# A change to a kernel

A Trainium2 kernel in raw Bass. Each change is traced through the code before it is run; then its result is given, and at the end why.

## The inputs

From the reference program:

~~~python
D_MODEL = 1024
BATCH = 1
SEQ = 256
DEPTH = 2
HEAD_DIM = 64
N_HEADS = D_MODEL // HEAD_DIM
N_HEADS_A = N_HEADS // 4
N_HEADS_B = N_HEADS // 4
N_HEADS_C = N_HEADS - N_HEADS_A - N_HEADS_B
WIDTH_A = N_HEADS_A * HEAD_DIM
WIDTH_B = N_HEADS_B * HEAD_DIM
WIDTH_C = N_HEADS_C * HEAD_DIM
DIFF_DIM = HEAD_DIM // 2
ROPE_THETA = 500000.0
ROPE_FRACTION = 4
Q_BLOCK = 128
MOBA_BLOCK = 256
MOBA_TOPK = 3
MOBA_Q_CHUNK = 32
DILATED_PATTERNS = ((128, 1), (512, 4), (2048, 16))
SW_BLOCK = 128
D_FF = ((8 * D_MODEL // 3 + 255) // 256) * 256
CONV_WIDTH = 3
EPS = 1e-6
NEG_INF = -1e30
DEPTH_2 = 1
SSM_WIDTH = D_MODEL // 2
SSM_GROUP = 16
SSM_GROUPS = SSM_WIDTH // SSM_GROUP
SSM_STATE = 64
DT_MIN = 1e-3
DT_MAX = 1e-1
ATTN_HEADS = 8
ATTN_KV_HEADS = 2
ATTN_WIDTH = ATTN_HEADS * HEAD_DIM
IDX_HEADS = 8
IDX_DIM = 32
TOPK_MAX = 256
ROPE_THETA_2 = 10000.0
NEG_BIG = -1e30
PEER_HEADS = 8
PEER_KEYS = 128
PEER_EXPERTS = PEER_KEYS * PEER_KEYS
PEER_KEY_DIM = 128
PEER_TOPK = 16
def setup_inputs(seed=0):
    out = dict(first_inputs(seed))
    for name, value in second_inputs(seed + 1).items():
        if name != "x":
            out[name + "_2"] = value
    return out
def setup_inputs(seed=0):
    import zlib
    import numpy as np
    out = dict(_drawn_inputs(seed))
    spreads = {}
    factors = {'a_re_2': 200.0,
     'norm_f_g_2': 22.961,
     'a_im_2': 32.4,
     'log_dt_2': 34.992,
     'b_re_2': 35.432,
     'b_im_2': 35.992,
     'c_re_2': 38.952,
     'c_im_2': 38.976}
    for name, (base, spread) in spreads.items():
        noise = np.random.default_rng([zlib.crc32(name.encode()), seed]).standard_normal(out[name].shape)
        drawn = base * np.exp(spread * noise) if base else spread * noise
        out[name] = __import__('jax').numpy.asarray(drawn.astype(out[name].dtype))
    for name, factor in factors.items():
        out[name] = (out[name] * factor).astype(out[name].dtype)
    return out
~~~

## The kernel

This version passes the check below. Parts that the changes do not touch are left out, as marked.

~~~python
import math
from contextlib import ExitStack
import numpy as np
import concourse.bass as bass
from concourse import mybir
F32 = mybir.dt.float32
F32R = mybir.dt.float32r
I32 = mybir.dt.int32
U32 = mybir.dt.uint32
BF16 = mybir.dt.bfloat16
ALU = mybir.AluOpType
ACTF = mybir.ActivationFunctionType
# ... lines 13 to 23 left out
NTILE = 22
LAM_INIT = [0.8 - 0.6 * math.exp(-0.3 * layer) for layer in range(DEPTH)]
K_ID, K_IOTA, K_MC, K_MD, K_CA, K_SA, K_CI, K_SI, K_INV, K_T = 0, 128, 256, 768, 1280, 1344, 1408, 1440, 1472, 1484
K_W = K_T + 256
# ... lines 28 to 33 left out
S_AIM = S_ARE + 16
S_W = S_AIM + 16
# ... lines 36 to 38 left out
    def up(self, *events):
        self.n += self.step
        for ev in events:
            self.values[ev] = self.n
        return self.sem
class Engine:
    def __init__(self, e, counting):
        self.e, self.counting, self.met = e, counting, {}
    def wait_ge(self, signal, *events):
        if not events:
            value = signal.n
        elif self.counting:
            value = 0
        else:
            value = max(signal.values[ev] for ev in events)
        if value > self.met.get(signal.name, 0):
            self.met[signal.name] = value
            self.e.wait_ge(signal.sem, value)
class Count:
    def then_inc(self, sem, n):
        return self
# ... lines 60 to 63 left out
    tensor_tensor_scan = tensor_tensor_reduce = copy_predicated = reciprocal = op
    max = max_index = match_replace = op
# ... lines 66 to 72 stand in the diff
            return where.enter_context(nc.sbuf_tensor(name, [128, n], dt))
        gcol_s = scoped(ctx, "gcol", 96)
        xs = scoped(ctx, "xs", 2048)
        ids = scoped(ctx, "ids", 128)
# ... lines 77 to 85 left out
        con_s = scoped(early, "con", 1664)
# ... lines 87 to 92 left out
        mix = scoped(sc_l, "mix", 2048)[:, :].rearrange("p (t d) -> p t d", t=2)
# ... lines 94 to 96 left out
        qkv = scoped(sc_a, "qkv", 6144)[:, :].rearrange("p (t n) -> p t n", t=2)
# ... lines 98 to 121 left out
        banks = [ctx.enter_context(nc.psum_tensor(f"bank{i}", [128, 512], F32)) for i in range(8)]
        def signal(name, step=1):
            return Signal(ctx.enter_context(nc.semaphore(name)), name, step)
# ... lines 125 to 133 stand in the diff
            first[name] = len(plan)
            plan.extend(units)
        def quarters(w, split=True):
# ... lines 137 to 143 stand in the diff
            stage(("wup", L), [(wup_d[L, f], 1024, True) for f in range(2 * NTILE)])
            stage(("wdown", L), [(wdown_d[L, f], 1024, True) for f in range(NTILE)])
        stage(("row", "g"), [(rows_d[4], 1024, False)])
# ... lines 147 to 164 left out
        n_units = len(plan)
        slot = [i % 6 if i < n_early else (i - n_early) % 4 for i in range(n_units)]
        held, halves_of, before, halved = [], [], {}, {}
# ... lines 168 to 180 left out
        J_GATE, N_GR = 59, 64
        normed = [first["wup", L] for L in range(DEPTH)] + [first["win", 1], first["wpq"]]
# ... lines 183 to 189 stand in the diff
                lower.append("d")
            elif i in (first["win", 1] + 1, first["win", 1] + 3):
                lower.append("d")
            elif any(u <= i < u + 4 for u in normed):
                lower.append("p")
            elif i >= first["ut"]:
                lower.append("dp"[i % 2])
            elif i >= first["wpq"]:
                lower.append("dp"[i % 2])
# ... lines 199 to 206 stand in the diff
                elif first["wdown", L] + 6 <= i < first["wdown", L] + NTILE:
                    lower.append("d")
# ... lines 209 to 236 left out
        def con(c, n):
            return con_s[:, c - 128:c - 128 + n]
        def sml(c, n):
            return sml_s[:, c:c + n]
# ... lines 241 to 246 stand in the diff
        maskC = con(K_MC, 512).rearrange("p (t k) -> p t k", t=2)
        maskD = con(K_MD, 512).rearrange("p (t k) -> p t k", t=2)
        pos_i = stat(2).bitcast(I32)
        neghalf = stat(8)
        ss, ms, rstd, rstg, sqg = stat(4), stat(2), stat(2), stat(2), stat(2)
# ... lines 252 to 357 left out
        S = RT(4096).rearrange("p (t n c) -> p t n c", t=2, n=16)
# ... lines 359 to 362 left out
        pos = RT(128).bitcast(U32).rearrange("p (h k) -> p h k", h=8)
# ... lines 364 to 380 left out
        bank_of = {}
        def ps(*item):
            return banks[bank_of[item]][:, :]
# ... lines 384 to 387 left out
        def quad(bank, n=4):
# ... lines 389 to 392 left out
        OUT_STEPS = [((34, ), ()), ((), ()), ((36, ), (38, )), ((40, ), (42, )), ((44, ), (46, )), ((), ()), ((), ()), ((), ())]
# ... lines 394 to 396 left out
        def sp(q):
# ... lines 398 to 405 left out
            for t in range(2):
                q.wait_ge(dve_out, ("fin", t))
                q.e.dma_start(out_d[tcols(t), :], x[:, t, :]).then_inc(out_sent.up(("out", t)), 16)
            q.wait_ge(out_sent, ("out", 0), ("out", 1))
        def pe(p):
            emptied = [None] * 8
            turn = [0]
            def rot(of=range(8)):
                turn[0] += 1
                return list(of)[turn[0] % len(of)]
            def claim(b):
                if emptied[b]:
                    p.wait_ge(emptied[b][0], *emptied[b][1:])
            def mm(out, pairs):
# ... lines 420 to 435 left out
            def turned(st, src, ncol, ts, after, of=range(8)):
                for t in ts:
                    for k0, n in parts(st, 0, ncol // 4):
                        b = rot(of)
                        claim(b)
                        p.wait_ge(*after(t, k0 // 4))
                        for k in range(n):
                            m = p.e.transpose(banks[b][:, k * 128:k * 128 + 128], src[:, t, (k0 + k) * 128:(k0 + k + 1) * 128], ids[:, :])
# ... lines 444 to 449 stand in the diff
                        b = rot()
                        claim(b)
                        p.wait_ge(dve_out, ("nrm", st, t))
                        for k in range(4):
                            m = p.e.transpose(banks[b][:, k * 128:k * 128 + 128], src[:, t, (4 * q + k) * 128:(4 * q + k + 1) * 128], ids[:, :])
                        m.then_inc(pe_out.up(("T", st, t, q)), 1)
                        bank_of["T", st, t, q] = b
                        emptied[b] = (dve_out if q else act_out, ("hT", st, t, q))
            def by_tokens(tag, units, n_slabs, cw, nu, kper, off, ready, empties, of=range(8), skew=(), between=None, at=(0, 1), whole=hTw):
                for n in range(n_slabs):
                    bs = [rot(of), rot(of)]
                    order = [(h, t) for h in range(nu) for t in range(2)]
                    if n in skew:
                        order.sort(key=lambda ht: ht[1])
                    for h, t in order:
                        i, b = units[n * nu + h], bs[t]
                        if n in skew[:1] and (h, t) == at and between:
                            between()
                        if t == 0:
                            unit(i)
                        if h == 0:
                            claim(b)
                        if plan[i][2]:
                            m = mm3(banks[b][:, 0:cw], [hT(("n",), off + h * kper + k, tcols(t)) for k in range(kper)],
                                    [unit_pair(i, k, kper, slice(0, cw)) for k in range(kper)], h == 0, h == nu - 1,
                                    lambda k: ready(t, h * kper + k))
                        else:
                            for k in range(kper):
                                ready(t, h * kper + k)
                                m = p.e.matmul(banks[b][:, 0:cw], whole[:, off + h * kper + k, tcols(t)], unit_whole(i, k, kper, slice(0, cw)),
                                               start=h == 0 and k == 0, stop=h == nu - 1 and k == kper - 1)
                        if h == nu - 1:
                            bank_of[tag, n, t] = b
                            emptied[b] = empties(n, t)
                            m.then_inc(pe_out.up(("mm", tag, n, t), ("used", i) if t else None), 1)
                        elif t:
                            m.then_inc(pe_out.up(("used", i)), 1)
                        if t:
                            yield
            def by_features(tag, u0, n_slabs, kt, c2, off, ready, empties):
                for n in range(n_slabs):
                    i = u0 + n
                    unit(i)
                    for c in range(c2):
# ... lines 494 to 504 left out
                        m.then_inc(pe_out.up(("mm", tag, c2 * n + c), ("used", i) if c == c2 - 1 else None), 1)
# ... lines 506 to 508 left out
            def ready_tokens(st):
                return lambda t, k: p.wait_ge(dve_out, ("hT", st, t, part_of(st, k)))
            def whole_at(st, t, q):
                p.wait_ge(dve_out if q else act_out, ("hT", st, t, q))
            def ready_whole(st):
                return lambda t, k: whole_at(st, t, k // 4)
            def ready_whole_both(st):
# ... lines 516 to 521 stand in the diff
                    claim(score_bank(i))
                    ready(i)
                for i in pair:
                    nk, qT, kT = maps[i][0:3]
                    b = score_bank(i)
                    mm(banks[b][:, 0:128 * nk], [(qT, kT)]).then_inc(pe_out.up(("sc", tag, i)), 1)
# ... lines 528 to 550 left out
            def kept_streaming(n, b):
                claim(b)
# ... lines 553 to 559 stand in the diff
                    p.wait_ge(dve_out, ("qkT", L, 4 * g))
                    p.wait_ge(act_out, ("qkT", L, 4 * g + 2))
                def v_ready(i):
                    n = (1, 2, 4, 5)[maps1[i][8]]
                    p.wait_ge(dve_out, ("ev", "win", L, n, 0))
                    p.wait_ge(act_out, ("ev", "win", L, n, 1))
                def qk_turned(js, of=(0, 1)):
                    for j in js:
                        b = rot(of)
                        claim(b)
                        p.wait_ge(pool_out if j // 4 else dve_out, ("rope", L, j // 4))
# ... lines 571 to 576 left out
                def out_turned(g, of):
                    b = rot(of)
                    claim(b)
                    p.wait_ge(dve_out, ("mix", L, g))
# ... lines 581 to 595 left out
                def out_unit(j, halves, between=()):
                    n, h = WOUT[j]
                    i = first["wout", L] + j
                    for t in halves:
# ... lines 600 to 606 left out
                        if h == 3:
                            bank_of[("wout", L), n, t] = b
                            emptied[b] = (dve_out, ("xa", L, t, n))
                            m.then_inc(pe_out.up(("mm", ("wout", L), n, t), ("used", i) if t else None), 1)
                        elif t:
                            m.then_inc(pe_out.up(("used", i)), 1)
                        if t == 0:
# ... lines 614 to 622 stand in the diff
                        slab_banks[:] = [5, 6]
                    qk_turned(QK_TURNS.get(k, ()), [turn_bank(c) for c in att_steps[k] if c] or (0, 1))
# ... lines 625 to 628 left out
                for j in range(6):
                    ahead, between = OUT_STEPS[j]
# ... lines 631 to 661 left out
                acc = [[rot() for _ in range(2)] for _ in range(2)]
                for f, t in down_order:
# ... lines 664 to 666 left out
                    for n in range(2):
                        b = acc[t][n]
                        if f == 0:
                            claim(b)
# ... lines 671 to 684 stand in the diff
            def input_unit(c, of):
                i, b = of_kind["u"][c], rot(of)
# ... lines 687 to 692 left out
                m.then_inc(pe_out.up(("mm", "u", c), ("used", i)), 1)
# ... lines 694 to 755 left out
            def index_scores(i):
                pair = (i, i + 1)
                at = [rot(side), rot(side)]
# ... lines 759 to 849 left out
            run(by_tokens("wout2", range(first["wout2"], n_units), 2, 512, 4, 2, 0, ready_tokens("me"), lambda n, t: (dve_out, ("xa", 2, t, n)), skew=(0, 1),
                          between=lambda: me_turned(1)))
            spare = rot()
# ... lines 853 to 922 left out
        def act(a):
            def load(out, src, sig, ev):
                a.e.dma_start(out, src).then_inc(sig.up(ev), 16)
            at = [0]
            def stream(i):
                stream_up_to(until[i])
            def stream_up_to(last):
                while at[0] <= last:
                    u = at[0]
                    at[0] += 1
                    if plan[u][2]:
                        a.wait_ge(slot_in[slot[u]], ("raw", u))
                        if halves_of[u] is not None:
                            a.wait_ge(pe_out, ("used", halves_of[u]))
                        a.e.activation(high_of(u), raw_of(u), ACTF.Copy).then_inc(act_hi.up(("hi", u)), 1)
            def do(out, src, f, ev, **kw):
                a.e.activation(out, src, f, **kw).then_inc(act_out.up(ev), 1)
            def squares(st, t, src, spare, n, *after):
                a.wait_ge(*after)
                do(spare, src, ACTF.Square, ("sq", st, t, n), scale=1.0 / 32, accum_out=ss[:, 2 * t + n:2 * t + n + 1])
            def half_squares(st, t, buf, n, *after):
                squares(st, t, x[:, t, 512 * n:512 * n + 512], buf[:, t, 512 * n:512 * n + 512], n, *after)
            def stream_to_norm(st, first_u, row, buf, ev):
# ... lines 946 to 955 left out
                turned(st, (1,), 2)
            def turned(st, ts, nq):
                for t in ts:
# ... lines 959 to 964 stand in the diff
                if held_by(maps, i) is not None:
# ... lines 966 to 968 left out
            def weights_copied(tag, maps, buf, c):
                if pair_of(maps, c) and c // 2 % 2:
                    a.wait_ge(pe_out, ("eT", tag, c))
# ... lines 972 to 987 stand in the diff
                        if j // 2 % 2:
                            a.wait_ge(pe_out, ("qkT", L, j))
                            do(qkT[:, j:j + 2, :], ps("qkT", L, j)[:, :].rearrange("p (s t) -> p s t", s=2), ACTF.Copy, ("qkT", L, j))
# ... lines 991 to 993 left out
                def att_step(c):
                    for i in pair_of(maps1, c):
                        exps(("a", L), maps1, att, i)
# ... lines 997 to 1006 stand in the diff
                        a.wait_ge(dve_out, "ra")
# ... lines 1008 to 1015 left out
                    if k == STATES[0] - 1 and L == 0:
                        a.wait_ge(sml_in, "sml")
# ... lines 1018 to 1023 left out
                for j in range(6):
# ... lines 1025 to 1027 left out
                    ahead, between = OUT_STEPS[j]
# ... lines 1029 to 1053 left out
                def y_high(f):
                    a.wait_ge(pool_out, ("ym", L, f))
# ... lines 1056 to 1060 left out
                for f in range(NTILE):
                    stream(first["wup", L] + 2 * f)
                    stream(first["wup", L] + 2 * f + 1)
                    if f >= 4:
                        a.wait_ge(pool_out, ("y", L, f - 4))
# ... lines 1066 to 1068 left out
                        do(cb[f % 4][half], ps("up", L, f)[:, 256 * half:256 * half + 256], ACTF.Identity, ("c", L, f, half), scale=col[:, 2:3], bias=col[:, 3:4])
# ... lines 1070 to 1075 left out
                for f, t in down_order:
                    if f == NTILE - 1 and L:
                        squares("g", t, x[:, t, :], hn2[:, t, :], 0, dve_out, ("xd", L, t, 1))
# ... lines 1079 to 1088 stand in the diff
                    stream(first["row", "g"])
            stream(first["row", "n", 2])
            a.wait_ge(pe_out, ("used", first["wdown", 1] + NTILE - 1))
            a.e.dma_start(ssb[:, 0:1024], wsm_d[:, 0:1024]).then_inc(wsb_in.up("wsb"), 16)
            a.e.dma_start(cw, wsm_d[:, 1024:2048]).then_inc(wsc_in.up("wsc"), 16)
            for t in range(2):
                a.wait_ge(pe_out, ("T", ("n", 2), t, 0))
                do(hTw[:, 0:4, tcols(t)], quad(ps("T", ("n", 2), t, 0)), ACTF.Copy, ("hT", ("n", 2), t, 0))
            def input_unit(c):
                a.wait_ge(pe_out, ("mm", "u", c))
# ... lines 1099 to 1104 left out
            def queries():
                for n in range(2):
                    for h in range(4):
                        if h == 3:
                            for t in range(2):
                                a.wait_ge(pe_out, ("mm", "wqkv", n, t))
                                do(proj[:, t, n * 512:(n + 1) * 512], ps("wqkv", n, t), ACTF.Copy, ("ev", "wqkv", n, t))
                        yield
            def index_queries():
                for t in range(2):
                    a.wait_ge(pe_out, ("mm", "wqk", 0, t))
                    do(proj[:, t, 1024:1064], ps("wqk", 0, t)[:, 0:40], ACTF.Copy, ("ev", "wqk", 0, t))
                yield
            def gates_projected():
                for n in range(4):
                    for h in range(4):
                        if h == 3:
                            for t in range(2):
                                tag = ("wga", n, t) if n < 3 else ("wga3", 0, t)
                                a.wait_ge(pe_out, ("mm", *tag))
                                do(gates[:, t, n * 512:(n + 1) * 512], ps(*tag), ACTF.Sigmoid if n < 3 else ACTF.Copy, ("ev", "wga", n, t))
# ... lines 1126 to 1197 left out
                    do(S[:, t, n:n + 4, :], quad(ps("S", t, n)), ACTF.Copy, ("S", t, n))
# ... lines 1199 to 1238 left out
        def dve(v):
            at = [0]
            def stream(i):
                stream_up_to(until[i])
            def stream_up_to(last):
                while at[0] <= last:
                    u = at[0]
                    at[0] += 1
                    if plan[u][2] and lower[u] == "d":
                        v.wait_ge(act_hi, ("hi", u))
                        v.e.tensor_tensor(low_of(u), raw_of(u), high_of(u).bitcast(F32), ALU.subtract).then_inc(dve_lo.up(("lo", u)), 1)
# ... lines 1250 to 1262 left out
            def copy(out, a, ev=None, alone=False):
                if not alone:
                    v.wait_ge(dve_out)
                v.e.tensor_copy(out, a).then_inc(dve_out.up(ev), 1)
# ... lines 1267 to 1272 left out
            def mean(st, t, halves=True):
                v.wait_ge(act_out, ("sq", st, t, 1 if halves else 0))
                if halves:
                    ts(ms[:, t:t + 1], ss[:, 2 * t + 1:2 * t + 2], ss[:, 2 * t:2 * t + 1], EPS, ALU.add, ALU.add, ("ms", st, t))
                else:
                    ts(ms[:, t:t + 1], ss[:, 2 * t:2 * t + 1], EPS, None, ALU.add, None, ("ms", st, t))
            def scale(st, t, buf, row):
                v.wait_ge(pool_out, ("rs", st, t))
                v.wait_ge(slot_in[slot[row]], ("raw", row))
                v.wait_ge(dve_out)
                for q in range(2):
                    half = slice(512 * q, 512 * q + 512)
                    v.e.scalar_tensor_tensor(buf[:, t, half], x[:, t, half], rstd[:, t:t + 1], raw_of(row)[:, half], ALU.mult, ALU.mult
                                             ).then_inc(dve_out.up(("nrm", st, t, q), ("used", row) if t and q else None), 1)
# ... lines 1287 to 1292 stand in the diff
                        halves_low(st, k, n, tcols(t), quad(ps("T", st, t, k), n), ("hTh", st, t, k), ("hT", st, t, k))
            def reduced(out, src, tmp, quarter, ev):
# ... lines 1295 to 1304 left out
            def opening():
                v.wait_ge(pos_in, "pos")
                v.wait_ge(con_in, "con")
# ... lines 1308 to 1313 left out
                v.wait_ge(sml_in, "sml")
# ... lines 1315 to 1400 left out
            def masked(tag, maps, buf, i):
                nk, mask, scale, b = maps[i][0], maps[i][4], maps[i][5], score_bank(i)
# ... lines 1403 to 1413 left out
            def to_norm(st, tag, first_u, row, buf, ev):
                def added(n, t):
                    v.wait_ge(pe_out, ("mm", tag, n, t))
# ... lines 1417 to 1430 left out
                scale(st, 1, buf, row)
                turned(st, (0,), 2, 1)
                turned(st, (1,), 2)
# ... lines 1434 to 1444 stand in the diff
                def difference(t):
# ... lines 1446 to 1462 left out
                    v.wait_ge(pool_out, ("rs", DIFF, L, t))
# ... lines 1464 to 1493 left out
                def added(t, n):
                    v.wait_ge(pe_out, ("mm", ("wout", L), n, t))
# ... lines 1496 to 1507 stand in the diff
                    stream(first["win", L] + k)
                    if L == 0 and k in STATES:
                        next(constants_, None)
                    if k == 3:
                        v.wait_ge(act_out, "cosP", ("ev", "win", L, 0, 1))
# ... lines 1513 to 1515 left out
                for j in range(6):
# ... lines 1517 to 1519 left out
                    ahead, between = OUT_STEPS[j]
# ... lines 1521 to 1552 left out
                        bank = ps("up", L, f)[:, 256 * half:256 * half + 256]
# ... lines 1554 to 1559 left out
                for f, t in down_order:
# ... lines 1561 to 1564 left out
                    if f == NTILE - 1:
# ... lines 1566 to 1568 left out
                        if L:
# ... lines 1570 to 1575 left out
                            v.wait_ge(pool_out, ("rs", "g", t))
# ... lines 1577 to 1579 left out
                            v.wait_ge(pool_out, ("rs", ("n", 2), t))
                            tt(sqg[:, t:t + 1], rstg[:, t:t + 1], rstd[:, t:t + 1], ALU.mult)
                            v.wait_ge(slot_in[slot[row2]], ("raw", row2))
                            v.wait_ge(dve_out)
# ... lines 1584 to 1594 stand in the diff
            for t in range(2):
                v.wait_ge(pe_out, ("T", ("n", 2), t, 1))
                copy(hTw[:, 4:8, tcols(t)], quad(ps("T", ("n", 2), t, 1)), ("hT", ("n", 2), t, 1), alone=True)
            krb = kr.unsqueeze(2).broadcast_to([128, 16, 32])
            kib = ki.unsqueeze(2).broadcast_to([128, 16, 32])
            v.wait_ge(wsb_in, "wsb")
# ... lines 1601 to 1606 left out
            v.wait_ge(wsc_in, "wsc")
# ... lines 1608 to 1721 left out
                    copy(S[:, t, n:n + 4, :], quad(ps("S", t, n)), ("S", t, n), alone=True)
# ... lines 1723 to 1825 left out
            for t in range(2):
# ... lines 1827 to 1832 left out
                v.wait_ge(pool_out, ("rs", "o", t))
                v.wait_ge(slot_in[slot[first["row", "o"]]], ("raw", first["row", "o"]))
                stt(x[:, t, :], x[:, t, :], rstd[:, t:t + 1], raw_of(first["row", "o"]), ALU.mult, ALU.mult, ("fin", t))
        def pool(g):
            at = [0]
            def stream(i):
                while at[0] <= until[i]:
                    u = at[0]
                    at[0] += 1
                    if plan[u][2] and lower[u] == "p":
                        g.wait_ge(act_hi, ("hi", u))
                        g.e.tensor_tensor(low_of(u), raw_of(u), high_of(u).bitcast(F32), ALU.subtract).then_inc(pool_lo.up(("lo", u)), 1)
            def tt(out, a, b, op, ev=None, alone=False):
                if not alone:
                    g.wait_ge(pool_out)
                g.e.tensor_tensor(out, a, b, op).then_inc(pool_out.up(ev), 1)
            def root(st, t):
                g.wait_ge(dve_out, ("ms", st, t))
                tt((rstg if st == "g" else rstd)[:, t:t + 1], ms[:, t:t + 1], neghalf[:, 0:1], ALU.pow, ("rs", st, t))
            def stream_to_norm(st, first_u, row):
                root(st, 0)
                g.wait_ge(dve_out, ("nrm", st, 0, 1))
                stream(first_u)
                root(st, 1)
                g.wait_ge(dve_out, ("nrm", st, 1, 1))
# ... lines 1858 to 1861 left out
            def rope(u, half, cos, sin, tmp, ev):
# ... lines 1863 to 1871 left out
                tt(ts4[3], x1, sb_, ALU.mult)
# ... lines 1873 to 1882 stand in the diff
                    if c - 3 in (11, 19):
                        t = (c - 14) // 8
                        g.wait_ge(dve_out, ("ms", DIFF, L, t))
                        tt(rlam[t], rlam[t], neghalf[:, 0:4], ALU.pow, ("rs", DIFF, L, t))
# ... lines 1887 to 1892 stand in the diff
                        rope(view[ROPES[k]], 8, cosp[:, :, 4:12], sinp[:, :, 4:12], spare, ("rope", L, ROPES[k]))
# ... lines 1894 to 1899 left out
                for t in range(2):
                    root(("f", L), t)
                    g.wait_ge(dve_out, ("nrm", ("f", L), t, 1))
# ... lines 1903 to 1917 left out
                for f, t in down_order:
                    if f == NTILE - 1:
                        if L:
                            root("g", t)
# ... lines 1922 to 1932 stand in the diff
                csb = cs.unsqueeze(1).broadcast_to([128, 2, 2, 256])
# ... lines 1934 to 1938 left out
                if n == 2 * N_ROPE + 1:
                    cosI = con(K_CI, 32).rearrange("p (t f) -> p t f", t=2)
                    sinI = con(K_SI, 32).rearrange("p (t f) -> p t f", t=2)
                    g.wait_ge(act_out, ("ev", "wqk", 0, 1))
# ... lines 1943 to 1964 left out
        for engine in (pe, sp, act, dve, pool):
# ... lines 1966 to 1997 left out
        for dim, kc, ks in ((64, K_CA, K_SA), (32, K_CI, K_SI)):
# ... lines 1999 to 2003 left out
    for rot, o in ((8, 0), (16, 4)):
# ... lines 2005 to 2008 left out
def slabs(w, width):
    d, n = w.shape
    return w.reshape(d // 128, 128, n // width, width).transpose(2, 1, 0, 3).reshape(n // width, 128, -1)
def feat(v):
    return v.reshape(-1, 128).T
def layout(i):
# ... lines 2015 to 2026 left out
    s[:, S_DSK:S_DSK + 4] = feat(np.asarray(i["d_skip_2"])[0])
    s[:, S_LDT:S_LDT + 16] = np.repeat(np.asarray(i["log_dt_2"])[0].reshape(16, 2), 64, axis=1).T
# ... lines 2029 to 2034 stand in the diff
    rows = np.concatenate([np.arange(s, s + 256) for s in (0, 512, 768, 256)])
    a["win"] = np.stack([slabs(w_in[l][:, cols], 512) for l in range(DEPTH)])
    a["wout"] = np.stack([slabs(np.asarray(i["w_out"])[l][rows], 512) for l in range(DEPTH)])
    up = np.asarray(i["w_up"]).reshape(DEPTH, 8, 128, 2, NTILE, 128)
# ... lines 2039 to 2064 left out
    u = np.asarray(i["peer_u_2"])[0].reshape(128, 128, 8, 128)
    a["ut"] = u.transpose(1, 3, 2, 0).reshape(128, 128, 1024)
# ... lines 2067 to 2073 stand in the diff
    from concourse.bass_utils import run_bass_kernel_spmd as _run
    nc = _bacc.Bacc("TRN2", target_bir_lowering=False, num_devices=1, dynamic_dma_scratch_size=1024)
    made = layout(inputs)
    arrays, args = {}, []
    for name in _ORDER:
        a = np.ascontiguousarray(made[name])
        arrays[f"in_{name}_dram"] = a
        args.append(nc.dram_tensor(f"in_{name}_dram", a.shape, mybir.dt.from_np(a.dtype), kind="ExternalInput").ap())
# ... lines 2082 to 2086 left out
~~~

## The check

Each version is built for the chip and then run in the instruction-level simulator with its race detector on. The run must end, and the outputs must be finite and agree with the reference within bounds. A version can fail by a data race, a semaphore race, a deadlock, NaN or inf, wrong values, a read of memory that it has not written, or a refusal by the build. The simulator fills memory that was never written with NaN and refuses most reads of bytes that still belong to an earlier tile. The race detector takes semaphore waits and drains, with what follows from them, as order. Queue order serves between TensorE's matmuls and transposes, except in the row-tile case below; on another engine it does not order a compute instruction's write after an earlier compute instruction's read, whatever the distance. It also counts as data races, when nothing orders them, two engines on one PSUM bank and 32-partition quadrant, reads included; two matmuls from different row tiles of one tiling mode into one bank and quadrant; and two Pool instructions in which different Q7 cores both read or both write the same 16 partitions, the cores being counted from each operand's start partition. A wait on an engine's compute instruction covers its earlier compute instructions. Most reads of SBUF or PSUM bytes last written under another tensor's name are refused, padding included.

## Change 1, to the kernel above

~~~diff
--- before.py
+++ after.py
@@ -66,7 +66,7 @@
 def tcols(t):
     return slice(t * 128, (t + 1) * 128)
 ALLC = slice(0, 256)
-def program(nc, x_d, pos_d, consts_d, smalls_d, win_d, wout_d, wup_d, wdown_d, rows_d, wu_d, wqkv_d, wqk_d, wga_d, wsm_d,
+def program(nc, x_d, pos_d, consts_d, smalls_d, gcol_d, win_d, wout_d, wup_d, wdown_d, rows_d, wu_d, wqkv_d, wqk_d, wga_d, wsm_d,
             wglu_d, wsu_d, wau_d, wout2_d, wpq_d, keys_d, ut_d, vt_d, out_d, spill_d):
     with ExitStack() as ctx:
         def scoped(where, name, n, dt=F32):
@@ -125,9 +125,9 @@
         pe_out, act_out, dve_out, pool_out = [signal(n) for n in ("pe_out", "act_out", "dve_out", "pool_out")]
         act_hi, dve_lo, pool_lo = [signal(n) for n in ("act_hi", "dve_lo", "pool_lo")]
         slot_in = [signal(f"slot{i}_in", 16) for i in range(6)]
-        x0_in, x1_in, pos_in, id_in, con_in, sml_in, wsb_in, wsc_in, out_sent, spilled, back_in = [
-            signal(n, 16) for n in ("x0_in", "x1_in", "pos_in", "id_in", "con_in", "sml_in", "wsb_in", "wsc_in", "out_sent", "spilled", "back_in")]
-        signals = [pe_out, act_out, dve_out, pool_out, act_hi, dve_lo, pool_lo, x0_in, x1_in, pos_in, id_in, con_in, sml_in, wsb_in, wsc_in,
+        x0_in, x1_in, pos_in, id_in, g_in, con_in, sml_in, wsb_in, wsc_in, out_sent, spilled, back_in = [
+            signal(n, 16) for n in ("x0_in", "x1_in", "pos_in", "id_in", "g_in", "con_in", "sml_in", "wsb_in", "wsc_in", "out_sent", "spilled", "back_in")]
+        signals = [pe_out, act_out, dve_out, pool_out, act_hi, dve_lo, pool_lo, x0_in, x1_in, pos_in, id_in, g_in, con_in, sml_in, wsb_in, wsc_in,
                    out_sent, spilled, back_in] + slot_in
         plan, first = [], {}
         def stage(name, units):
@@ -137,7 +137,6 @@
             return [(w[:, h * 1024:h * 1024 + 1024], 1024, split) for h in range(w.shape[1] // 1024)]
         WOUT = [(0, 0), (0, 1), (1, 0), (1, 1), (0, 2), (1, 2), (0, 3), (1, 3)]
         for L in range(DEPTH):
-            stage(("row", "n", L), [(rows_d[L], 1024, False)])
             stage(("win", L), sum([quarters(win_d[L, n]) for n in range(6)], []))
             stage(("wout", L), [quarters(wout_d[L, n])[h] for n, h in WOUT])
             stage(("row", "f", L), [(rows_d[2 + L], 1024, False)])
@@ -183,7 +182,7 @@
         lower = []
         for i in range(n_units):
             if i < 6:
-                lower.append("pd"[i % 2])
+                lower.append("dp"[i % 2])
             elif first["ut"] <= i < first["ut"] + J_GATE:
                 lower.append("p")
             elif first["ut"] <= i < first["vt"]:
@@ -199,8 +198,8 @@
             elif i >= first["wglu"]:
                 lower.append("p")
             else:
-                L = 0 if i < first["row", "n", 1] else 1
-                if first["row", "n", L] + 7 <= i < first["wdown", L] - 5 and not (L == 0 and i < first["win", 0] + 6):
+                L = 0 if i < first["win", 1] else 1
+                if first["win", L] + 6 <= i < first["wdown", L] - 5 and not (L == 0 and i < first["win", 0] + 6):
                     lower.append("ddp"[i % 3])
                 elif first["wdown", L] <= i < first["wdown", L] + 6:
                     lower.append("p")
@@ -241,6 +240,15 @@
         def hT_of(st):
             o = 16 if st[0] == "f" else 0
             return [w[:, o:o + 2048].rearrange("p (k t) -> p k t", k=8) for w in (hh, hl)]
+        def gcol(st, k):
+            return gcol_s[:, 8 * (st[1] + 2 * (st[0] == "f")) + k:8 * (st[1] + 2 * (st[0] == "f")) + k + 1]
+        def blocks(st, t):
+            return ((0, 2), (2, 2), (4, 2), (6, 2)) if st[0] == "f" and t else ((0, 4), (4, 4))
+        def block_of(st, t, k):
+            return [(k0, n) for k0, n in blocks(st, t) if k0 <= k < k0 + n][0]
+        def turned_block(st, t, k):
+            k0 = block_of(st, t, k)[0]
+            return ps("T", st, t, k0)[:, (k - k0) * 128:(k - k0) * 128 + 128]
         def hT(st, k, cols):
             return [w[:, k, cols] for w in hT_of(st)]
         iota = con(K_IOTA, 128)
@@ -444,6 +452,15 @@
                         m.then_inc(pe_out.up(("T", st, t, k0)), 1)
                         bank_of["T", st, t, k0] = b
                         emptied[b] = (dve_out, ("hT", st, t, k0))
+            def x_turned(st, t, k0, b, *after):
+                claim(b)
+                p.wait_ge(*after)
+                n = block_of(st, t, k0)[1]
+                for k in range(k0, k0 + n):
+                    m = p.e.transpose(banks[b][:, (k - k0) * 128:(k - k0) * 128 + 128], x[:, t, k * 128:(k + 1) * 128], ids[:, :])
+                m.then_inc(pe_out.up(("T", st, t, k0)), 1)
+                bank_of["T", st, t, k0] = b
+                emptied[b] = (dve_out, ("hT", st, t, k0 + n - 1))
             def turned_whole(st, src, ts):
                 for t in ts:
                     for q in range(2):
@@ -516,6 +533,8 @@
                 return lambda k: (whole_at(st, 0, k // 4), whole_at(st, 1, k // 4))
             def ready_both(st):
                 return lambda k: p.wait_ge(dve_out, ("hT", st, 0, part_of(st, k)), ("hT", st, 1, part_of(st, k)))
+            def ready_block(st):
+                return lambda t, k: p.wait_ge(dve_out, ("hT", st, t, k))
             def scores(tag, maps, c, ready):
                 pair = pair_of(maps, c)
                 for i in pair:
@@ -553,7 +572,9 @@
                 for k in range(n):
                     p.e.transpose(banks[b][:, 128 * (k % 4):128 * (k % 4) + 128], ids[:, :], ids[:, :])
             p.wait_ge(id_in, "id")
-            turned(("n", 0), mix, 8, (0, 1), lambda t, q: (dve_out, ("nrm", ("n", 0), t, q)))
+            for q in range(2):
+                for t in range(2):
+                    x_turned(("n", 0), t, 4 * q, 4 + 2 * q + t, (x0_in, x1_in)[t], "x")
             for L in range(DEPTH):
                 def qk_ready(i):
                     g = maps1[i][8]
@@ -614,9 +635,9 @@
                             for c in between:
                                 att_steps_of(c)
                 slab_banks = list(range(8))
-                slabs = by_tokens(("win", L), range(first["win", L], n_units), 6, 512, 4, 2, 0, ready_tokens(("n", L)),
-                                  lambda n, t: (act_out if t else dve_out, ("ev", "win", L, n, t)), of=slab_banks, skew=(0,),
-                                  between=(lambda: turned(("n", 1), mix, 8, (1,), lambda t, q: (dve_out, ("nrm", ("n", 1), t, q)))) if L else None, at=(3, 0))
+                slabs = by_tokens(("win", L), range(first["win", L], n_units), 6, 512, 4, 2, 0, ready_block(("n", L)),
+                                  lambda n, t: (act_out if t else dve_out, ("ev", "win", L, n, t)), of=slab_banks, skew=(0,) if L else (),
+                                  between=(lambda: [x_turned(("n", 1), 1, 4 * q, rot(), dve_out, ("xd", 0, 1, q)) for q in range(2)]) if L else None, at=(3, 0))
                 for k in range(24):
                     next(slabs)
                     if k == 7:
@@ -671,14 +692,16 @@
                         p.wait_ge(pool_out, ("y", L, f))
                         m = mm3(banks[b][:, :], [(yTh[:, f, tcols(t)], yTl[:, f, tcols(t)])], [unit_pair(i, 0, 1, slice(n * 512, (n + 1) * 512))],
                                 f == 0, f == NTILE - 1)
+                        if L == 0 and (f, t, n) == (NTILE - 2, 1, 0):
+                            spare = [b for b in range(8) if b not in acc[0] + acc[1] and (b - turn[0]) % 8 not in (1, 2)]
+                            for q in range(2):
+                                x_turned(("n", 1), 0, 4 * q, spare[q], dve_out, ("xd", 0, 0, q))
                         if f == NTILE - 1:
                             bank_of["down", L, t, n] = b
                             emptied[b] = (dve_out, ("xd", L, t, n))
                             m.then_inc(pe_out.up(("down", L, t, n), ("used", i) if t and n else None), 1)
                         elif t and n:
                             m.then_inc(pe_out.up(("used", i)), 1)
-                if L == 0:
-                    turned(("n", 1), mix, 8, (0,), lambda t, q: (dve_out, ("nrm", ("n", 1), t, q)), of=[b for b in range(8) if b not in acc[1]])
             turned_whole(("n", 2), hn2, (0, ))
             kept_streaming(30, rot())
             turned_whole(("n", 2), hn2, (1, ))
@@ -959,6 +982,11 @@
                     for k, n in parts(st, 0, nq):
                         a.wait_ge(pe_out, ("T", st, t, k))
                         do(hT_of(st)[0][:, k:k + n, tcols(t)], quad(ps("T", st, t, k), n), ACTF.Copy, ("hTh", st, t, k))
+            def x_high(st, t, ks):
+                for k in ks:
+                    a.wait_ge(pe_out, ("T", st, t, block_of(st, t, k)[0]))
+                    a.wait_ge(g_in, "g")
+                    do(hT_of(st)[0][:, k, tcols(t)], turned_block(st, t, k), ACTF.Identity, ("hTh", st, t, k), scale=gcol(st, k))
             def exps(tag, maps, buf, i):
                 nk, scale = maps[i][0], maps[i][5]
                 a.wait_ge(dve_out, ("msk", tag, i))
@@ -972,16 +1000,18 @@
                     do(*turned_pair(maps, buf, c), ACTF.Copy, ("eTc", tag, c))
             load(x[:, 0, :], x_d[:, 0, :], x0_in, "x")
             load(ids[:, :], consts_d[:, 0:128], id_in, "id")
+            load(gcol_s[:, 0:32], gcol_d, g_in, "g")
             load(pos_i, pos_d, pos_in, "pos")
             for t in range(2):
-                squares(("n", 0), t, x[:, t, :], mix[:, t, :], 0, (x0_in, x1_in)[t], "x")
-            stream_up_to(first["win", 0])
+                x_high(("n", 0), t, range(4))
+            stream_up_to(first["win", 0] + 1)
             load(con_s[:, 0:K_W - 128], consts_d[:, 128:K_W], con_in, "con")
             load(sml(0, S_W), smalls_d, sml_in, "sml")
-            turned(("n", 0), (0, ), 2)
-            stream_up_to(first["win", 0] + 1)
-            turned(("n", 0), (1, ), 2)
-            stream(0)
+            for t in range(2):
+                x_high(("n", 0), t, range(4, 8))
+            stream_up_to(first["win", 0] + 2)
+            for t in range(2):
+                squares(("n", 0), t, x[:, t, :], mix[:, t, :], 0, (x0_in, x1_in)[t], "x")
             for L in range(DEPTH):
                 def qk_turned(js):
                     for j in js:
@@ -997,10 +1027,13 @@
                     weights_copied(("a", L), maps1, att, c - 2)
                 for k in range(24):
                     if k == 0 and L:
-                        turned(("n", 1), (1,), 2)
+                        x_high(("n", 1), 1, range(8))
+                        half_squares(("n", 1), 1, mix, 0, dve_out, ("xd", 0, 1, 0))
+                        half_squares(("n", 1), 1, mix, 1, dve_out, ("xd", 0, 1, 1))
                     if k % 4 == 3:
                         a.wait_ge(pe_out, ("mm", ("win", L), k // 4, 1))
-                        do(qkv[:, 1, k // 4 * 512:k // 4 * 512 + 512], ps(("win", L), k // 4, 1), ACTF.Copy, ("ev", "win", L, k // 4, 1))
+                        a.wait_ge(pool_out, ("rs", ("n", L), 1))
+                        do(qkv[:, 1, k // 4 * 512:k // 4 * 512 + 512], ps(("win", L), k // 4, 1), ACTF.Identity, ("ev", "win", L, k // 4, 1), scale=rstd[:, 1:2])
                     qk_turned(QK_TURNS.get(k, ()))
                     stream(first["win", L] + k)
                     if k == 0 and L == 0:
@@ -1079,10 +1112,10 @@
                         a.wait_ge(act_out, ("sq", "g", t, 0))
                         squares("g", t, mix[:, t, :], hn2[:, t, :], 1, dve_out, ("xg", t))
                     elif f == NTILE - 1:
-                        if t:
-                            turned(("n", 1), (0,), 2)
-                        half_squares(("n", 1), t, mix, 0, dve_out, ("xd", L, t, 0))
-                        half_squares(("n", 1), t, mix, 1, dve_out, ("xd", L, t, 1))
+                        if t == 0:
+                            x_high(("n", 1), 0, range(8))
+                            half_squares(("n", 1), 0, mix, 0, dve_out, ("xd", L, 0, 0))
+                            half_squares(("n", 1), 0, mix, 1, dve_out, ("xd", L, 0, 1))
                     if t:
                         stream(first["wdown", L] + f)
                 if L:
@@ -1287,6 +1320,12 @@
             def halves_low(st, k0, n, cols, src, hi, ev):
                 v.wait_ge(act_out, hi)
                 tt(hT_of(st)[1][:, k0:k0 + n, cols], src, hT_of(st)[0][:, k0:k0 + n, cols].bitcast(F32), ALU.subtract, ev, alone=True)
+            def x_low(st, t, ks):
+                for k in ks:
+                    v.wait_ge(act_out, ("hTh", st, t, sum(block_of(st, t, k)) - 1))
+                    v.wait_ge(g_in, "g")
+                    v.e.scalar_tensor_tensor(hT_of(st)[1][:, k, tcols(t)], turned_block(st, t, k), gcol(st, k), hT_of(st)[0][:, k, tcols(t)].bitcast(F32),
+                                             ALU.mult, ALU.subtract).then_inc(dve_out.up(("hT", st, t, k)), 1)
             def turned(st, ts_, nq, q0=0):
                 for t in ts_:
                     for k, n in parts(st, q0, nq):
@@ -1434,11 +1473,13 @@
                 stream(first_u + 7)
                 stream(row)
             for t in range(2):
+                x_low(("n", 0), t, range(4))
+            stream_up_to(first["win", 0])
+            for t in range(2):
+                x_low(("n", 0), t, range(4, 8))
+            stream_up_to(first["win", 0] + 2)
+            for t in range(2):
                 mean(("n", 0), t, False)
-                scale(("n", 0), t, mix, first["row", "n", 0])
-            stream_up_to(first["win", 0])
-            turned(("n", 0), (0, 1), 2)
-            stream(0)
             opening_, constants_ = opening(), state_constants()
             for L in range(DEPTH):
                 spare = [mix[:, t, c:c + 128] for t in range(2) for c in (768, 896)]
@@ -1496,12 +1537,13 @@
                     add_to_x(n, t, ps(("wout", L), n, t), ("xa", L, t, n))
                 for k in range(24):
                     if k == 0 and L:
-                        turned(("n", 1), (1,), 2)
-                        v.wait_ge(pe_out, ("mm", ("win", L), 0, 0))
-                        copy(qkv[:, 0, 0:512], ps(("win", L), 0, 0), ("ev", "win", L, 0, 0), alone=True)
-                    elif k == 0 or k % 4 == 3 and k > 3:
+                        x_low(("n", 1), 1, range(8))
+                        mean(("n", 1), 1)
+                    if k == (0 if L else 3) or k % 4 == 3 and k > 3:
                         v.wait_ge(pe_out, ("mm", ("win", L), k // 4, 0))
-                        copy(qkv[:, 0, k // 4 * 512:k // 4 * 512 + 512], ps(("win", L), k // 4, 0), ("ev", "win", L, k // 4, 0), alone=True)
+                        v.wait_ge(pool_out, ("rs", ("n", L), 0))
+                        v.e.tensor_scalar(qkv[:, 0, k // 4 * 512:k // 4 * 512 + 512], ps(("win", L), k // 4, 0), rstd[:, 0:1], None, ALU.mult
+                                          ).then_inc(dve_out.up(("ev", "win", L, k // 4, 0)), 1)
                     if L == 0 and k in OPENING:
                         next(opening_, None)
                     qk_turned(QK_TURNS.get(k, ()))
@@ -1584,11 +1626,10 @@
                             v.e.scalar_tensor_tensor(hn2[:, t, :], mix[:, t, :], sqg[:, t:t + 1], raw_of(row2), ALU.mult, ALU.mult
                                                      ).then_inc(dve_out.up(("nrm", ("n", 2), t), ("used", row2) if t else None), 1)
                         else:
-                            if t:
-                                turned(("n", 1), (0,), 2)
-                            mean(("n", 1), t)
-                            scale(("n", 1), t, mix, first["row", "n", 1])
-                            if t:
+                            if t == 0:
+                                x_low(("n", 1), 0, range(8))
+                                mean(("n", 1), 0)
+                            else:
                                 stream(first["wdown", L] + f)
                 if L:
                     stream(first["row", "g"])
@@ -1873,10 +1914,6 @@
                 tt(x1, ts4[0], ts4[1], ALU.subtract)
                 tt(x2, ts4[2], ts4[3], ALU.add, ev)
             g.e.memset(neghalf, -0.5).then_inc(pool_out.up("neghalf"), 1)
-            for t in range(2):
-                root(("n", 0), t)
-            g.wait_ge(dve_out, ("nrm", ("n", 0), 1, 1))
-            stream(0)
             for L in range(DEPTH):
                 spare = [mix[:, t, c:c + 128] for t in range(2) for c in (768, 896)]
                 def att_step(c):
@@ -1887,6 +1924,10 @@
                 for k in range(24):
                     if k < 23:
                         stream(first["win", L] + k)
+                    if k == 0:
+                        if L == 0:
+                            root(("n", 0), 0)
+                        root(("n", L), 1)
                     if k in ROPES and ROPES[k] != DIFF:
                         g.wait_ge(dve_out, ("ev", "win", L, k // 4, 0), ("rope", L, DIFF))
                         g.wait_ge(act_out, "cosP", ("ev", "win", L, k // 4, 1))
@@ -1922,11 +1963,11 @@
                             root(("n", 2), t)
                             g.wait_ge(dve_out, ("nrm", ("n", 2), t))
                         else:
-                            root(("n", 1), t)
-                            g.wait_ge(dve_out, ("nrm", ("n", 1), t, 1))
+                            if t == 0:
+                                root(("n", 1), 0)
                     if t:
                         stream(first["wdown", L] + f)
-                stream(first["row", "n", 1] if L == 0 else first["row", "g"])
+                stream(first["wdown", 0] + NTILE - 1 if L == 0 else first["row", "g"])
             stream(first["row", "n", 2])
             for n in range(16):
                 cs = tab_s[:, :].rearrange("p (a n t) -> p a n t", a=2, n=16)[:, :, n, :]
@@ -2029,6 +2070,7 @@
     s[:, S_ARE:S_ARE + 16] = np.asarray(i["a_re_2"])[0].reshape(16, 128).T
     s[:, S_AIM:S_AIM + 16] = np.asarray(i["a_im_2"])[0].reshape(16, 128).T
     a["smalls"] = s
+    a["gcol"] = np.concatenate([feat(np.asarray(g)) for g in (i["g_mix"][0], i["g_mix"][1], i["g_ffn"][0], i["g_ffn"][1])], axis=1)
     w_in = np.asarray(i["w_in"])
     starts = (0, 256, 512, 1536, 2048, 2560, 1792, 2304, 2816, 768, 1024, 1280)
     cols = np.concatenate([np.arange(s, s + 256) for s in starts])
@@ -2067,7 +2109,7 @@
     v = np.asarray(i["peer_v_2"])[0].reshape(128, 128, 1024)
     a["vt"] = v.transpose(1, 0, 2)
     return a
-_ORDER = ["x", "pos", "consts", "smalls", "win", "wout", "wup", "wdown", "rows", "wu", "wqkv", "wqk", "wga", "wsm", "wglu", "wsu",
+_ORDER = ["x", "pos", "consts", "smalls", "gcol", "win", "wout", "wup", "wdown", "rows", "wu", "wqkv", "wqk", "wga", "wsm", "wglu", "wsu",
           "wau", "wout2", "wpq", "keys", "ut", "vt"]
 def kernel(**inputs):
     import concourse.bacc as _bacc
~~~

### Trace

1. Hunks in order.
 - `program` gains `gcol_d`; semaphore `g_in` (step 16) is added.
 - `("row","n",L)` units leave the plan, so `first["win",0]` is 0 and later unit numbers shift.
 - `lower` swaps parity for units 0–5 and rebases its bounds.
 - `gcol`, `blocks`, `block_of`, `turned_block` are added.
 - PE: `x_turned` transposes `x` instead of `mix`; layer 0 uses banks 4–7; layer 1 t=0 is issued inside the down loop, t=1 in slab 0.
 - ACT: `x_high` writes the high half with `scale=gcol`; squares move later; the t=1 eviction scales by `rstd[:, 1:2]`.
 - DVE: `x_low` replaces scale and turned; the t=0 eviction scales by `rstd[:, 0:1]`.
 - Pool: roots move. Layout: `gcol`, and its place in `_ORDER`.

2. Arithmetic. The old operand was x·rstd·g, and rstd is one value per token. After `win` the tokens are output partitions, so `rstd[:, t:t+1]` on eviction is the same factor. `feat(v)` gives `[p,k] = v[128k+p]`; four of them give [128,32]. For ("n",1), k=7 the column is 15, within the 32 loaded into the 96-wide `gcol_s`. The signature and `_ORDER` both place gcol after smalls. All six slabs on both t are scaled.

3. High and low halves. ACT computes fma(x, g, 0), rounded to the output type; DVE computes x·g − hi. Is the DVE operand set legal? One tensor input is PSUM (`turned_block`), the other SBUF, with an SBUF [P,1] scalar; all start at partition 0. The Trainium skill's Vector page permits per-partition scalars, and its PSUM page allows one PSUM tensor input. `Identity` with a pointer scale already appears in the up evictions.

4. Startup on PE: (q,t) = (0,0),(0,1),(1,0),(1,1) go to banks 4,5,6,7, each waiting for `x0_in` or `x1_in`; `id_in` is waited first. Could ACT and DVE meet in one bank? ACT reads k=0..3 of bank 4; `x_low` k=0 waits `("hTh", st, t, sum(block_of)-1)`, event 3, which is the last ACT read of that bank. Block (4,4) gives event 7. The reuse record is `("hT",st,t,k0+n-1)`, the last DVE read. No pair of engines overlaps. Slab 0 draws banks 1 and 2, slab 1 banks 3 and 4; bank 4 is claimed after event 3.

5. Could startup stall? ACT does both t for k 0–3, units 0 and 1, k 4–7, unit 2, then squares. DVE does the first lows, unit 0 ("d"), the second lows, unit 2 ("d"), then the means, which wait for the squares. Unit 1 is Pool's. Pool at k=0 streams up to `until[0]`, then takes both roots. ACT streams `first["win",0]` at its own k=0, before its k=3 wait for `("rs",("n",0),1)`. DVE's slab 0 eviction is now at k=3, matching `skew=()` in layer 0, where t=0 finishes only at h=3. There is no cycle in the printed lines; `until` itself is left out.

6. `at=(3,0)`: the positional arguments give nu=4, kper=2, so h=3 exists. In layer 1 slab 0 is ordered t=0 first; before (3,0) the two t=1 blocks are transposed into two rotated banks, waiting `("xd",0,1,q)`. Block q covers x columns 512q to 512q+511, exactly that half's add.

7. Down loop insertion at (20,1,0). The four accumulators occupy turns T+1 to T+4. `turn[0]` is T+4, so the filter drops T+5 and T+6 and leaves T+7 and T+8: two banks for q=0,1. Slab 0 of layer 1 then takes T+5 and T+6, and its between step takes T+7 and T+8, claimed through ("hT",("n",1),0,3) and (…,7). DVE's `x_low` for t=0 needs nothing later from PE, so that claim resolves. The transposes do not touch the open accumulation banks, so no `first_mm` clears a partial sum. The comprehension's `b` does not overwrite the loop's `b`.

8. Would PE wait on itself here? It waits `("xd",0,0,q)`, which needs (21,0) finished before (20,1). `down_order` is left out. If it puts the t=0 tail ahead of the t=1 tail there is no cycle; plain f-major order would hang. A separately named order shared by PE, ACT, DVE and Pool fits a t-split tail, but the printed lines do not prove it. This stays a residual risk.

9. Writing hT early. ACT and DVE now write ("n",1) t=0 halves while PE still reads `yTh` and `yTl` for (20,1,1) and (21,1). Overlap of those buffers? During the up loop y is produced while `("f",0)` at offset 16 is still read, so y should not share words 16–2063. The up matmuls precede T(("n",1),0,0) on PE, and ACT waits for that event. Sharing of only the first 16 words cannot be excluded from the print, though nothing suggests it.

10. WAR on `x`. PE now reads x. The next write is `xa`, after `("mm",("wout",L),n,t)`, a later PE instruction; a wait on it covers the transposes. The xd(0,1) adds touch the other t.

11. `rstd`, `ms`, `ss`. Root ("f",0),1 rewrites `rstd[:,1]`, which ACT read in the evictions: Pool waits DVE's ms, DVE waits ACT's later squares, so the order follows. Root ("n",1),1 waits ms, after DVE's f scale reads. `ms[:,1]` was read by root ("n",0),1; ACT waited for that rs before its f squares, which DVE waits for. `neghalf` is covered by the `pool_out` wait in `tt`.

12. `mix`. ACT's squares now write it later. Pool's rope scratch there waits `("ev","win",L,k//4,1)`, later on ACT. DVE's means wait for the squares before its own mix use in both layers.

13. Layer 1, k=0. ACT needs T for t=1; PE reaches it after units win+0..2 have both halves, and win+3 is DVE's before it waits for (0,0). The old code had the same between point, but both old row units `("row","n",L)` are gone, so slots and `until` shift by two here; the `until` lines are left out. Pool's `root(("n",1),0)` precedes this in the down loop, so DVE's new rs wait is met; `root(("n",1),1)` follows `stream(win+0)`, whose highs ACT streams before its k=3 wait.

14. Weighing. Banks, halves, scalars and reuse close on printed waits. The riskiest new access is PE's read of `x[:,0]` inside the down loop; it is ordered by `dve_out, ("xd", 0, 0, q)` and lands in banks the filter keeps free. The remaining doubt is a hang through `down_order` or `until`, with no printed evidence for it. The forecast is a pass.

Verdict before the run: it passes the check (chance of passing: 77 in 100).

### Result

The version passed the check.

## Why change 1 passed

A near version failed with a data race:

~~~text
PsumBankConflict: PSUM bank conflict (core 0): DVE READ(bank4) and the earlier Activation READ(bank4) both use PSUM bank 4, partitions 0-31, and nothing orders them: the earlier instruction is Activation instruction #12 and engine DVE is only synchronized with Activation instructions through #5.
Prior Instruction I-1114 : ACT Activation out=[dt.float32r@hh_set+768:[[2304, 128], [1, 128]]] in=[dt.float32@bank4_set+384:[[512, 128], [1, 128]], 0, dt.float32@gcol_set+3:[[96, 128], [1, 1]], 0] func=ActivationFunctionType.Identity  update:S[act_out]++1
[cut]
~~~

From that version to this one (the hunks that bear on the fault; 5 others are left out):

~~~diff
--- before.py
+++ after.py
@@ -243,6 +243,11 @@
         def gcol(st, k):
             return gcol_s[:, 8 * (st[1] + 2 * (st[0] == "f")) + k:8 * (st[1] + 2 * (st[0] == "f")) + k + 1]
+        def blocks(st, t):
+            return ((0, 2), (2, 2), (4, 2), (6, 2)) if st[0] == "f" and t else ((0, 4), (4, 4))
+        def block_of(st, t, k):
+            return [(k0, n) for k0, n in blocks(st, t) if k0 <= k < k0 + n][0]
         def turned_block(st, t, k):
-            return ps("T", st, t, k // 4 * 4)[:, k % 4 * 128:k % 4 * 128 + 128]
+            k0 = block_of(st, t, k)[0]
+            return ps("T", st, t, k0)[:, (k - k0) * 128:(k - k0) * 128 + 128]
         def hT(st, k, cols):
             return [w[:, k, cols] for w in hT_of(st)]
@@ -997,17 +1003,11 @@
             load(gcol_s[:, 0:32], gcol_d, g_in, "g")
             load(pos_i, pos_d, pos_in, "pos")
-            for k in range(2):
-                for t in range(2):
-                    x_high(("n", 0), t, (k, ))
-            stream_up_to(first["win", 0])
-            for k in range(2, 4):
-                for t in range(2):
-                    x_high(("n", 0), t, (k, ))
+            for t in range(2):
+                x_high(("n", 0), t, range(4))
             stream_up_to(first["win", 0] + 1)
             load(con_s[:, 0:K_W - 128], consts_d[:, 128:K_W], con_in, "con")
             load(sml(0, S_W), smalls_d, sml_in, "sml")
-            for k in range(4, 8):
-                for t in range(2):
-                    x_high(("n", 0), t, (k, ))
+            for t in range(2):
+                x_high(("n", 0), t, range(4, 8))
             stream_up_to(first["win", 0] + 2)
             for t in range(2):
@@ -1323,5 +1323,5 @@
             def x_low(st, t, ks):
                 for k in ks:
-                    v.wait_ge(act_out, ("hTh", st, t, k))
+                    v.wait_ge(act_out, ("hTh", st, t, sum(block_of(st, t, k)) - 1))
                     v.wait_ge(g_in, "g")
                     v.e.scalar_tensor_tensor(hT_of(st)[1][:, k, tcols(t)], turned_block(st, t, k), gcol(st, k), hT_of(st)[0][:, k, tcols(t)].bitcast(F32),
@@ -1473,11 +1473,9 @@
                 stream(first_u + 7)
                 stream(row)
-            for k in range(2):
-                for t in range(2):
-                    x_low(("n", 0), t, (k, ))
+            for t in range(2):
+                x_low(("n", 0), t, range(4))
             stream_up_to(first["win", 0])
-            for k in range(2, 8):
-                for t in range(2):
-                    x_low(("n", 0), t, (k, ))
+            for t in range(2):
+                x_low(("n", 0), t, range(4, 8))
             stream_up_to(first["win", 0] + 2)
             for t in range(2):
~~~

The easiest break is startup bank 4. ACT's `x_high` and DVE's `x_low` both read the turned block of `("n", 0)`, t=0, k 0–3, and a PSUM bank holds all four k. The line that keeps them apart is `v.wait_ge(act_out, ("hTh", st, t, sum(block_of(st, t, k)) - 1))`: for blocks (0,4) and (4,4) it waits for events 3 and 7, ACT's last read of the bank.

The near version waited only for `("hTh", st, t, k)`. The message's prior instruction reads `bank4_set+384` with `gcol_set+3` and writes `hh_set+768`, so it is ACT's k=3, t=0. Its #12 fits the near order: four loads, four activations for k 0–1, unit 0's high half, then k=2 t=0, k=2 t=1, k=3 t=0. On that count #5 is k=0, t=0, so the DVE read is likely `x_low` of k=0, t=0; the printed message does not name it. Regrouping the k and t loops would not order the pair; the changed wait does.

The deciding rule comes from the check, with the message: two engines on one bank and quadrant conflict, reads included. The skill's PSUM page agrees, and measured ScalarE-read with VectorE-read collisions on trn2.

The trace in hindsight. The forecast was right. Step 4 decided it: it asked whether ACT and DVE could meet in one bank and closed that on events 3 and 7, the very wait the near version lacked. Recounted: gcol column 8·1+7 = 15; spare banks at offsets 3 and 4, which are T+7 and T+8; layer 0's slab 1 takes banks 3 and 4. Step 8 rested on the unprinted `down_order`, steps 5 and 13 on the unprinted `until`, and step 9 on unprinted buffer sharing. The pass settles these for the simulator: the wait on `("xd", 0, 0, q)` inside the down loop does not hang, and no race was found on the early hT writes.

To carry over. When two engines drain one PSUM bank piece by piece and the first does not wait for the second between pieces, check that the second engine's wait covers the first engine's last access to the whole bank, not only to the matching piece, even when both only read.
